# A change to a kernel

A Trainium2 kernel in Tile for eight cores. Each change is traced through the code before it is run; then its result is given, and at the end why.

## The inputs

From the reference program:

~~~python
D_MODEL = 1024
BATCH = 1
SEQ = 1024
DEPTH = 1
GRID_W = 64
N_ATT_HEADS = 8
ATT_HEAD_DIM = 64
D_ATT = N_ATT_HEADS * ATT_HEAD_DIM
WIN_H_MAX = 8
WIN_W = 16
Q_BLOCK_W = 16
KV_BLOCK_W = Q_BLOCK_W + WIN_W
N_COL_BLOCKS = GRID_W // Q_BLOCK_W
D_REC = D_MODEL
N_REC_BLOCKS = 16
REC_BLOCK = D_REC // N_REC_BLOCKS
CONV_W = 4
LRU_C = 8.0
N_DIR = 2
D_FF = 4 * D_MODEL
EPS = 1e-6
D_IN = 3 * D_ATT + 2 * D_REC + 2 * D_MODEL
SPLITS = [int(v) for v in np.cumsum([D_ATT, D_ATT, D_ATT, D_REC, D_REC, D_MODEL])]
kernel_name = "hybrid_natten_rglru_gated_encoder"
_drawn_inputs = setup_float32
def setup_float32(seed: int = 0) -> dict:
    key = jax.random.key(0)
    ks = jax.random.split(key, 20)
    f32 = jnp.float32
    nrm = lambda k, shape, fan_in: jax.random.normal(k, shape, f32) * (fan_in ** -0.5)
    x = jax.random.normal(ks[0], (BATCH, SEQ, D_MODEL), f32)
    ln1_g = 1.0 + 0.05 * jax.random.normal(ks[1], (DEPTH, D_MODEL), f32)
    w_in = nrm(ks[2], (DEPTH, D_MODEL, D_IN), D_MODEL)
    b_in = 0.02 * jax.random.normal(ks[3], (DEPTH, D_IN), f32)
    rpb = 0.02 * jax.random.normal(ks[4], (DEPTH, N_ATT_HEADS, 2 * WIN_H_MAX - 1, 2 * WIN_W - 1), f32)
    w_att_o = nrm(ks[5], (DEPTH, D_ATT, D_MODEL), D_ATT)
    conv_w = nrm(ks[6], (DEPTH, CONV_W, D_REC), CONV_W)
    conv_b = 0.02 * jax.random.normal(ks[7], (DEPTH, D_REC), f32)
    w_rg_a = nrm(ks[8], (DEPTH, N_DIR, N_REC_BLOCKS, REC_BLOCK, REC_BLOCK), REC_BLOCK)
    b_rg_a = 0.02 * jax.random.normal(ks[9], (DEPTH, N_DIR, D_REC), f32)
    w_rg_i = nrm(ks[10], (DEPTH, N_DIR, N_REC_BLOCKS, REC_BLOCK, REC_BLOCK), REC_BLOCK)
    b_rg_i = 0.02 * jax.random.normal(ks[11], (DEPTH, N_DIR, D_REC), f32)
    a_c = jax.random.uniform(ks[12], (DEPTH, N_DIR, D_REC), f32, 0.9, 0.999)
    a0 = a_c ** (1.0 / LRU_C)
    lru_lambda = jnp.log(a0) - jnp.log1p(-a0)
    w_rec_o = nrm(ks[13], (DEPTH, D_REC, D_MODEL), D_REC)
    w_out = nrm(ks[14], (DEPTH, D_MODEL, D_MODEL), D_MODEL)
    ln2_g = 1.0 + 0.05 * jax.random.normal(ks[15], (DEPTH, D_MODEL), f32)
    w_ff1 = nrm(ks[16], (DEPTH, D_MODEL, D_FF), D_MODEL)
    w_ff2 = nrm(ks[17], (DEPTH, D_FF, D_MODEL), D_FF)
    lnf_g = 1.0 + 0.05 * jax.random.normal(ks[18], (D_MODEL,), f32)
    return {"x": x, "ln1_g": ln1_g, "w_in": w_in, "b_in": b_in, "rpb": rpb,
            "w_att_o": w_att_o, "conv_w": conv_w, "conv_b": conv_b,
            "w_rg_a": w_rg_a, "b_rg_a": b_rg_a, "w_rg_i": w_rg_i, "b_rg_i": b_rg_i,
            "lru_lambda": lru_lambda, "w_rec_o": w_rec_o, "w_out": w_out,
            "ln2_g": ln2_g, "w_ff1": w_ff1, "w_ff2": w_ff2, "lnf_g": lnf_g}
def setup_float32(seed=0):
    import zlib
    import numpy as np
    out = dict(_drawn_inputs(seed))
    spreads = {}
    factors = {'rpb': 37.053, 'b_rg_a': 34.065, 'b_rg_i': 25.203}
    for name, (base, spread) in spreads.items():
        noise = np.random.default_rng([zlib.crc32(name.encode()), seed]).standard_normal(out[name].shape)
        drawn = base * np.exp(spread * noise) if base else spread * noise
        out[name] = __import__('jax').numpy.asarray(drawn.astype(out[name].dtype))
    for name, factor in factors.items():
        out[name] = (out[name] * factor).astype(out[name].dtype)
    return out
def setup_inputs():
    return {k: jnp.asarray(v).astype(jnp.bfloat16) for k, v in setup_float32(0).items()}
~~~

## The kernel

This version passes the check below.

~~~python
import concourse.bass as bass
from concourse import mybir
from concourse.masks import make_identity
from concourse.replica_groups import get_cc_xor_peer_info
BF = mybir.dt.bfloat16
F32 = mybir.dt.float32
AF = mybir.ActivationFunctionType
OP = mybir.AluOpType
AX = mybir.AxisListType
C8 = ("core_a", "core_b", "hbm")
EPS = 1e-6
KP = ((0, 1), (1, 3), (3, 5), (5, 8))
NC = 4
NEG = -1e30
def input_shard_spec():
    return {
        "x": (None, C8, None),
        "rpb": (None, C8, None, None),
        "conv_w": (None, None, C8),
        "conv_b": (None, C8),
        "w_rg_a": (None, None, C8, None, None),
        "b_rg_a": (None, None, C8),
        "w_rg_i": (None, None, C8, None, None),
        "b_rg_i": (None, None, C8),
        "lru_lambda": (None, None, C8),
        "w_ff1": (None, None, "hbm"),
        "w_ff2": (None, "hbm", None),
    }
def kernel(tc, ins, outs):
    nc = tc.nc
    G = [list(range(8))]
    V, S, T, P = nc.vector, nc.scalar, nc.tensor, nc.gpsimd
    import contextlib
    es = contextlib.ExitStack()
    with es:
        es.enter_context(tc.manual_schedule())
        wp = es.enter_context(tc.sbuf_pool(name="wp", bufs=1))
        wm = es.enter_context(tc.sbuf_pool(name="wm", bufs=1))
        keep = es.enter_context(tc.sbuf_pool(name="keep", bufs=1))
        psum = es.enter_context(tc.psum_pool(name="psum", bufs=4))
        dram = es.enter_context(tc.tile_pool(name="dram", bufs=1, space=bass.MemoryType.DRAM))
        ph1 = tc.sbuf_pool(name="ph1", bufs=1)
        p1 = ph1.__enter__()
        def bank(name):
            return psum.tile([128, 512], F32, tag="bank", name=name)
        def scbank(name):
            return psum.tile([128, 512], F32, tag="sc", bufs=4, name=name)
        def after(inst, other):
            tc.add_manual_dep(inst.ins, other.ins.name,
                              mybir.DependencyInfo(mybir.DependencyClass.Sync, mybir.DependencyReason.DATA),
                              reason="weight load pacing")
        attR = keep.tile([128, 8, 64], BF, name="attR")
        recR = keep.tile([128, 8, 128], BF, name="recR")
        gaR = keep.tile([128, 8, 128], BF, name="gaR")
        grR = keep.tile([128, 8, 128], BF, name="grR")
        xs = keep.tile([128, 1024], BF, name="xs")
        ident = keep.tile([128, 128], BF, name="ident")
        ident2 = keep.tile([128, 128], BF, name="ident2")
        cols = keep.tile([128, 48], F32, name="cols")
        halfc = keep.tile([128, 48], F32, name="halfc")
        ssq = keep.tile([128, 12], F32, name="ssq")
        epst = keep.tile([128, 1], F32, name="epst")
        quart = keep.tile([128, 1], F32, name="quart")
        bq8 = keep.tile([128, 1], F32, name="bq8")
        sp = keep.tile([128, 4, 2], F32, name="sp")
        n4 = keep.tile([128, 2], F32, name="n4")
        sm = keep.tile([128, 8, 4], F32, name="sm")
        fin = keep.tile([128, 16], F32, name="fin")
        pair = keep.tile([128, 64], F32, name="pair")
        quad = keep.tile([128, 128], F32, name="quad")
        rows1 = p1.tile([8, 128], BF, name="rows1")
        rows = p1.tile([48, 128], BF, name="rows")
        diagr = p1.tile([128, 128], BF, name="diagr")
        junk = p1.tile([128, 1024], BF, name="junk")
        zero = p1.tile([128, 512], BF, name="zero")
        hown = p1.tile([128, 8, 128], BF, name="hown")
        diag = p1.tile([128, 4, 128], BF, name="diag")
        wg = p1.tile([128, 4, 128], BF, name="wg")
        wqk = p1.tile([128, 8, 2, 64], BF, name="wqk")
        wv = p1.tile([128, 8, 64], BF, name="wv")
        vTs = p1.tile([128, 4, 8, 32], BF, name="vTs")
        wp2 = p1.tile([128, 1024], F32, name="wp2")
        upad = p1.tile([128, 1028], BF, name="upad")
        bias_ = [p1.tile([128, 1552], BF, name=f"bias{h}") for h in range(2)]
        bias = [b[:, 0:1536].rearrange("p (n k) -> p n k", n=4) for b in bias_]
        qT = p1.tile([64, 1024], BF, name="qT")
        kT = p1.tile([64, 1024], BF, name="kT")
        vsb = p1.tile([128, 4, 4, 64], BF, name="vsb")
        prs = [p1.tile([128, 384], BF, name=f"pr{i}") for i in range(4)] + [bias_[0][:, i * 384:(i + 1) * 384] for i in range(4)]
        pTs = [p1.tile([128, 3, 128], BF, name=f"pT{i}") for i in range(4)]
        attT = p1.tile([128, 512], BF, name="attT")
        ta = [p1.tile([128, 1024], F32, name=f"ta{d}") for d in range(2)]
        ti = [p1.tile([128, 1024], BF, name=f"ti{d}") for d in range(2)]
        a2 = [p1.tile([128, 1024], F32, name=f"a2{d}") for d in range(2)]
        wu = p1.tile([128, 1024], F32, name="wu")
        uc = p1.tile([128, 1024], BF, name="uc")
        gy = p1.tile([128, 1024], BF, name="gy")
        rec = p1.tile([128, 1024], BF, name="rec")
        wi = [p1.tile([128, 8, 128], BF, name=f"wi{s}") for s in range(4)]
        hT = [p1.tile([128, 8, 128 * (b - a)], BF, name=f"hT{a}") for a, b in KP]
        gt = [junk, p1.tile([128, 1024], BF, name="gt1")]
        watt = wm.tile([128, 4, 1024], BF, name="watt", offset=0)
        wrec = wm.tile([128, 8, 1024], BF, name="wrec", offset=8192)
        wout = wm.tile([128, 8, 1024], BF, name="wout", offset=24576)
        w1 = [wp.tile([128, 8, 512], BF, name=f"w1_{m}") for m in range(4)]
        tb = dram.tile([4, 16, 15, 32], BF, name="tb")
        neg = rec[0:64, 0:480]
        V.memset(neg, NEG)
        V.memset(epst[:], EPS)
        V.memset(rows[:], 0.0)
        V.memset(zero[:], 0.0)
        V.memset(quart[:], 0.25)
        V.memset(upad[:, 0:2], 0.0)
        V.memset(upad[:, 1026:1028], 0.0)
        nc.scalar.dma_start(out=xs[:], in_=ins["x"][0])
        nc.scalar.dma_start(out=rows1[:], in_=ins["ln1_g"][0].rearrange("(a c) -> a c", c=128))
        pid = nc.sync.partition_id()
        make_identity(nc, ident[:])
        S.activation(fin[:, 0:1], epst[:], AF.Sqrt)
        w_in = ins["w_in"][0].rearrange("(k p) c -> p k c", p=128)
        w_big = w_in[:, :, 1536:5632].rearrange("p k (s c) -> p k s c", s=4)
        w_qkv = w_in[:, :, 0:1536].rearrange("p k (s c) -> p k s c", s=3)
        b_in = ins["b_in"]
        bqkv = b_in[:, 0:1536].rearrange("o (s c) -> o s c", s=3)
        nc.sync.dma_start(out=wi[0][:], in_=w_big[:, :, 0, bass.ds(pid * 128, 128)])
        nc.gpsimd.dma_start(out=tb[:].rearrange("n c d k -> (n c) (d k)"), in_=neg)
        nc.sync.dma_start(out=rows[1:5, :], in_=b_in[0, 1536:5632].rearrange("(s c) -> s c", s=4)[:, bass.ds(pid * 128, 128)])
        nc.sync.dma_start(out=rows[0:1, :].rearrange("o (s c) -> o s c", s=2), in_=bqkv[:, 0:2, bass.ds(pid * 64, 64)])
        nc.sync.dma_start(out=rows[32:33, :].rearrange("o (s c) -> o s c", s=2),
                          in_=bqkv[:, 2, bass.ds(pid * 64, 64)].unsqueeze(1).broadcast_to([1, 2, 64]))
        for s in range(2):
            nc.sync.dma_start(out=wqk[:, :, s, :], in_=w_qkv[:, :, s, bass.ds(pid * 64, 64)])
        nc.gpsimd.dma_start(out=rows[14:16, :], in_=ins["lru_lambda"][0])
        nc.gpsimd.dma_start(out=rows[24:32, :], in_=ins["ln2_g"][0].rearrange("(a c) -> a c", c=128))
        nc.gpsimd.dma_start(out=rows[5:9, :], in_=ins["conv_w"][0])
        nc.gpsimd.dma_start(out=rows[9:10, :], in_=ins["conv_b"][:])
        nc.gpsimd.dma_start(out=rows[10:12, :], in_=ins["b_rg_a"][0])
        nc.gpsimd.dma_start(out=rows[12:14, :], in_=ins["b_rg_i"][0])
        tap = tb[:]
        rp = ins["rpb"][0, 0]
        def tbap(off, dims):
            return bass.AP(tensor=tap.tensor, offset=tap.offset + off, ap=dims)
        def rpap(off, dims):
            return bass.AP(tensor=rp.tensor, offset=rp.offset + off, ap=dims)
        CS, NS = 480, 7680
        for n in (1, 2):
            nc.sync.dma_start(out=tbap(n * NS, [[CS + 1, 16], [32, 15], [1, 16]]),
                              in_=rpap(7, [[0, 16], [31, 15], [1, 16]]))
        nc.sync.dma_start(out=tbap(0, [[32, 15], [CS, 8], [1, 16]]),
                          in_=rpap(15, [[31, 15], [-1, 8], [1, 16]]))
        nc.sync.dma_start(out=tbap(8 * CS, [[CS + 1, 8], [32, 15], [1, 16]]),
                          in_=rpap(7, [[0, 8], [31, 15], [1, 16]]))
        nc.sync.dma_start(out=tbap(3 * NS + 8, [[CS + 1, 8], [32, 15], [1, 16]]),
                          in_=rpap(7, [[0, 8], [31, 15], [1, 16]]))
        nc.sync.dma_start(out=tbap(8 * CS + 3 * NS + 16, [[32, 15], [CS, 8], [1, 16]]),
                          in_=rpap(7, [[31, 15], [-1, 8], [1, 16]]))
        wb = scbank("warm")
        for _ in range(9):
            T.matmul(wb[:], zero[:, 0:128], zero[:], start=True, stop=True)
        S.activation(junk[:, 0:512], xs[:, 0:512], AF.Square, accum_out=ssq[:, 0:1])
        V.scalar_tensor_tensor(hown[:, 4:8, :].rearrange("p a b -> p (a b)"), xs[:, 512:1024], 1.0, xs[:, 512:1024],
                               OP.mult, OP.mult, accum_out=ssq[:, 7:8])
        V.tensor_tensor(ssq[:, 0:1], ssq[:, 0:1], ssq[:, 7:8], OP.add)
        S.activation(ssq[:, 1:2], ssq[:, 0:1], AF.Sqrt, scale=1.0 / 1024, bias=epst[:])
        pst1 = psum.tile([128, 8], BF, tag="sc", bufs=4, name="pst1")
        T.transpose(pst1[:], rows1[:], ident[0:8, 0:8])
        V.reciprocal(ssq[:, 2:3], ssq[:, 1:2])
        V.tensor_scalar(diagr[:], ident[:], ssq[:, 2:3], None, OP.mult)
        V.tensor_copy(cols[:, 16:24], pst1[:])
        ccm = tc.collective(
            replica_groups=G, sems=8,
            shared_outs=[t[:] for t in hT] + [attR[:], recR[:], gaR[:], grR[:]])
        cc = ccm.__enter__()
        for j, (a, b) in enumerate(KP):
            ph = psum.tile([128, b - a, 128], F32, tag="sc", bufs=4, name=f"ph{j}")
            for k in range(a, b):
                T.matmul(ph[:, k - a, :], xs[:, k * 128:(k + 1) * 128], diagr[:], start=True, stop=True)
            V.tensor_tensor(hown[:, a:b, :], ph[:],
                            cols[:, 16 + a:16 + b].unsqueeze(2).broadcast_to([128, b - a, 128]), OP.mult)
            inc = cc.remote_dma_broadcast_einops(
                hT[j][:], hown[:, a:b, :].rearrange("p k f -> p (k f)"),
                remote_sem=cc.sems[j], repeat="R p f -> S p R f")
        gathered = cc.last_trigger
        P.memset(wg[:], 0.0)
        for b in range(2):
            for gi, nm in enumerate(("w_rg_a", "w_rg_i")):
                nc.gpsimd.dma_start(
                    out=wg[b * 64:(b + 1) * 64, 2 * gi:2 * gi + 2, b * 64:(b + 1) * 64],
                    in_=ins[nm][0][:, b].rearrange("d c e -> c d e"),
                )
        V.memset(bias_[0][:], NEG)
        V.memset(bias_[1][:], NEG)
        def bload(h):
            for rl in range(8):
                R = 8 * h + rl
                rs = min(max(R - 4, 0), 8)
                k0, d0 = rs - 4 * h, rs - R + 7
                bl = (nc.scalar if h == 0 and rl % 2 else nc.gpsimd).dma_start(
                    out=bias[h][(7 - rl) * 16:(8 - rl) * 16, :, k0 * 32:(k0 + 8) * 32],
                    in_=tap[:, :, d0:d0 + 8, :].rearrange("n c d k -> c n (d k)"),
                )
            return bl
        pst = psum.tile([128, 48], BF, tag="sc", bufs=4, name="pst")
        T.transpose(pst[:], rows[:], ident[0:48, 0:48])
        V.tensor_copy(cols[:, 0:16], pst[:, 0:16])
        V.tensor_copy(cols[:, 24:48], pst[:, 24:48])
        V.tensor_scalar(halfc[:, 0:16], cols[:, 0:16], 0.5, None, OP.mult)
        V.tensor_scalar(bq8[:], cols[:, 0:1], 0.125, None, OP.mult)
        lam = cols[:, 14:16]
        V.tensor_scalar(sp[:, 0], lam, -1.0, 0.0, OP.mult, OP.max)
        V.scalar_tensor_tensor(sp[:, 1], lam, -1.0, lam, OP.mult, OP.min)
        for j in range(4):
            V.tensor_scalar(diag[:, j, :], ident[:], cols[:, 5 + j:6 + j], None, OP.mult)
        S.activation(sp[:, 1], sp[:, 1], AF.Exp)
        S.activation(sp[:, 2], sp[:, 1], AF.Ln, bias=1.0)
        V.tensor_tensor(sp[:, 3], sp[:, 0], sp[:, 2], OP.add)
        V.tensor_scalar(n4[:], sp[:, 3], -4.0, None, OP.mult)
        S.activation(fin[:, 1:2], epst[:], AF.Tanh)
        wb2 = scbank("warm2")
        for _ in range(5):
            T.matmul(wb2[:], zero[:, 0:128], zero[:], start=True, stop=True)
        bias0 = bload(0)
        bload(1)
        P.tensor_scalar(ident2[:], ident[:], 2.0, None, OP.mult)
        P.tensor_tensor(pair[:], ident[:, 0:64], ident[:, 64:128], OP.add)
        for q in range(4):
            P.tensor_tensor(quad[:, q * 32:(q + 1) * 32], pair[:, 0:32], pair[:, 32:64], OP.add)
        for j in range(4):
            cc.wait_inc(cc.sems[j], inc, acquire=[hT[j][:]])
        def hblk(k, r):
            j = [a <= k < b for a, b in KP].index(True)
            kk = k - KP[j][0]
            return hT[j][:, r, kk * 128:(kk + 1) * 128]
        def zmm(ps, w, k, n):
            return T.matmul(ps[:].rearrange("p (a b) -> p a b", a=4), w, hblk(k, slice(4 * n, 4 * n + 4)),
                            start=(k == 0), stop=(k == 7))
        Ms = [lambda k: wi[0][:, k, :], lambda k: wqk[:, k].rearrange("p s c -> p (s c)")]
        zps = [[bank(f"z{m}{n}") for n in range(2)] for m in range(2)]
        for a, b in KP:
            for m in range(2):
                for n in range(2):
                    for k in range(a, b):
                        zmm(zps[m][n], Ms[m](k), k, n)
        stream = []
        def ld(out, in_, extra=None):
            d = nc.sync.dma_start(out=out, in_=in_)
            if len(stream) >= 4:
                after(d, stream[-4])
            if extra is not None:
                after(d, extra)
            stream.append(d)
            return d
        ld(wv[:], w_qkv[:, :, 2, bass.ds(pid * 64, 64)], gathered)
        for s in range(1, 4):
            ld(wi[s][:], w_big[:, :, s, bass.ds(pid * 128, 128)], bias0 if s == 2 else None)
        for t, nm, kt in ((watt, "w_att_o", 4), (wrec, "w_rec_o", 8), (wout, "w_out", 8)):
            v = ins[nm][0].rearrange("(k p) c -> p k c", p=128)
            for k in range(kt):
                ld(t[:, k], v[:, k])
        v1 = ins["w_ff1"][0].rearrange("(k p) c -> p k c", p=128)
        for m in range(2):
            for kq in range(4):
                ld(w1[m][:, 2 * kq:2 * kq + 2], v1[:, 2 * kq:2 * kq + 2, m * 512:(m + 1) * 512])
        for n in range(2):
            V.tensor_scalar(upad[:, 2 + n * 512:2 + (n + 1) * 512], zps[0][n][:], cols[:, 1:2], None, OP.add)
        for n in range(2):
            sl = slice(n * 512, (n + 1) * 512)
            S.activation(qT[:, sl].rearrange("p (m r c) -> p r m c", m=4, r=8)[:, ::-1],
                         zps[1][n][0:64, :].rearrange("p (r m c) -> p r m c", r=8, m=4), AF.Identity, bias=bq8[0:64], scale=0.125)
            S.activation(kT[:, sl], zps[1][n][64:128, :], AF.Identity, bias=cols[64:128, 0:1])
        for n in range(2):
            cb = bank(f"cv{n}")
            for j in range(4):
                T.matmul(cb[:], diag[:, j, :], upad[:, n * 512 + j:n * 512 + j + 512], start=(j == 0), stop=(j == 3))
            V.tensor_scalar(uc[:, n * 512:(n + 1) * 512], cb[:], cols[:, 9:10], None, OP.add)
        vps = scbank("vT")
        def vproj(ks):
            for k in ks:
                for n in range(2):
                    T.matmul(vps[n * 64:(n + 1) * 64, :].rearrange("p (a b) -> p a b", a=4), wv[:, k, :],
                             hblk(k, slice(4 * n, 4 * n + 4)),
                             start=(k == 0), stop=(k == 7), tile_position=(0, n * 64))
        cstart = [0, 8, 24, 32]
        sc = {}
        def scores(i):
            h, n = divmod(i, 4)
            sc[i] = scbank(f"sc{i}")
            c0 = cstart[n]
            T.matmul(sc[i][:, 0:384], ident[:], bias[h][:, n, :], start=True, stop=False)
            kv = kT[:].rearrange("p (r c) -> p r c", c=64)[:, 4 * h:4 * h + 12, c0:c0 + 32]
            T.matmul(sc[i][:, 0:384].rearrange("p (a b) -> p a b", b=32), qT[:, i * 128:(i + 1) * 128], kv, start=False, stop=True)
        def rmax(i):
            V.tensor_reduce(sm[:, i, 0:1], sc[i][:, 0:384], AX.X, OP.max, negate=True)
        def expo(i):
            S.activation(prs[i][:], sc[i][:, 0:384], AF.Exp, bias=sm[:, i, 0:1], accum_out=sm[:, i, 1:2])
        def norm(i):
            V.reciprocal(sm[:, i, 2:3], sm[:, i, 1:2])
            V.tensor_scalar(prs[i][:], prs[i][:], sm[:, i, 2:3], None, OP.mult)
        avs = {}
        def pv(i0):
            h, n0 = divmod(i0, 4)
            if n0 == 0:
                avs[h] = scbank(f"av{h}")
            for t in range(3):
                for n in (n0, n0 + 1):
                    T.matmul(avs[h][(n % 2) * 64:(n % 2 + 1) * 64, (n // 2) * 128:(n // 2 + 1) * 128],
                             vsb[:, h + t, n, :], pTs[n][:, t, :],
                             start=(t == 0), stop=(t == 2), tile_position=(0, (n % 2) * 64))
        def attout(h):
            S.activation(
                attT[:, h * 256:(h + 1) * 256].rearrange("p (r n c) -> p n r c", r=8, n=2)[:, :, ::-1],
                avs[h][:, 0:256].rearrange("p (n r c) -> p n r c", n=2, r=8), AF.Identity, bias=cols[:, 32:33])
        gps = {}
        def gmm(gi, d, n):
            gp = gps[gi, d, n] = bank(f"g{gi}{d}{n}")
            T.matmul(gp[:], wg[:, 2 * gi + d, :], uc[:, n * 512:(n + 1) * 512], start=True, stop=True)
        def gact(gi, d):
            for n in range(2):
                S.activation((ta, ti)[gi][d][:, n * 512:(n + 1) * 512], gps[gi, d, n][:], AF.Tanh,
                             bias=halfc[:, 10 + 2 * gi + d:11 + 2 * gi + d], scale=0.5)
        def gated(d):
            P.tensor_tensor(wp2[:], ti[d][:], uc[:], OP.mult)
            P.tensor_tensor(ti[d][:], wp2[:], uc[:], OP.add)
        def zhalf(w, n, name, get=bank):
            ps = get(name)
            for k in range(8):
                zmm(ps, w[:, k, :], k, n)
            return ps
        def square(d):
            V.tensor_scalar(ta[d][:], ta[d][:], 1.0, None, OP.min)
            V.tensor_tensor(a2[d][:], ta[d][:], ta[d][:], OP.mult)
        hdir = [rec, ti[1]]
        def rmul(d):
            V.tensor_tensor(wu[:], ti[d][:], a2[d][:], OP.mult)
        def rscan(d):
            if d == 0:
                V.tensor_tensor_scan(hdir[d][:], ta[d][:], wu[:], 0.0, OP.mult, OP.add)
            else:
                V.tensor_tensor_scan(hdir[d][:, ::-1], ta[d][:, ::-1], wu[:, ::-1], 0.0, OP.mult, OP.add)
        def ptr(i):
            ptp[i] = psum.tile([128, 3, 128], BF, tag="sc", bufs=4, name=f"ptp{i}")
            for t in range(3):
                T.transpose(ptp[i][:, t, :], prs[i][:, t * 128:(t + 1) * 128], ident[:])
        def ptc(i):
            S.copy(pTs[i % 4][:], ptp[i][:])
        ptp = {}
        def decay(d):
            S.activation(ta[d][:], ta[d][:], AF.Exp, bias=n4[:, d:d + 1], scale=n4[:, d:d + 1])
        def sqrtm(d):
            S.activation(a2[d][:], a2[d][:], AF.Sqrt, bias=quart[:], scale=-0.25)
        def gate_out(g, n, ps, col):
            S.activation(g[:, n * 512:(n + 1) * 512], ps[:], AF.Tanh, bias=halfc[:, col:col + 1], scale=0.5)
        vproj(range(0, 3))
        gmm(0, 0, 0)
        vproj(range(3, 4))
        gmm(0, 0, 1)
        gmm(1, 0, 0)
        gmm(1, 0, 1)
        gact(0, 0)
        decay(0)
        gact(1, 0)
        gated(0)
        vproj(range(4, 8))
        vv = vps[:].rearrange("p (r c) -> p r c", c=64)
        V.tensor_copy(vTs[:, 0::3].rearrange("p n r c -> p r n c"), vv.rearrange("p r (n c) -> p r n c", n=2))
        for n in (1, 2):
            V.tensor_copy(vTs[:, n], vv[:, :, cstart[n]:cstart[n] + 32])
        for n in range(2):
            gmm(0, 1, n)
        gact(0, 1)
        decay(1)
        scores(0)
        scores(1)
        for n in range(2):
            gmm(1, 1, n)
        gact(1, 1)
        gated(1)
        square(0)
        rmax(0)
        rmax(1)
        vtp = [psum.tile([128, 2, 4, 64], BF, tag="bank", name=f"vtp{b}") for b in range(2)]
        for gl in range(2):
            for n in range(4):
                for b in range(2):
                    T.transpose(vtp[b][:, gl, n, :],
                                vTs[b * 64:(b + 1) * 64, n, gl * 4:gl * 4 + 4, :].rearrange("p r c -> p (r c)"),
                                ident[b * 64:(b + 1) * 64, b * 64:(b + 1) * 64])
        expo(0)
        expo(1)
        scores(2)
        scores(3)
        rmax(2)
        rmax(3)
        expo(2)
        expo(3)
        for b in range(2):
            V.tensor_copy(vsb[:, 2 * b:2 * b + 2], vtp[b][:])
        square(1)
        for d in range(2):
            sqrtm(d)
        yps = [zhalf(wi[1], 0, "zy0")]
        for i in range(4):
            norm(i)
        for i in range(4, 8):
            scores(i)
            rmax(i)
            expo(i)
        rmul(0)
        rscan(0)
        yps.append(zhalf(wi[1], 1, "zy1"))
        gap = [zhalf(wi[2], 0, "zga0")]
        for i in range(4):
            ptr(i)
            ptc(i)
        for i in range(4, 8):
            norm(i)
        rmul(1)
        rscan(1)
        gap.append(zhalf(wi[2], 1, "zga1"))
        for n in range(2):
            S.activation(gy[:, n * 512:(n + 1) * 512], yps[n][:], AF.Gelu_apprx_tanh, bias=cols[:, 2:3])
        for n in range(2):
            gate_out(gt[0], n, gap[n], 3)
        gr0 = zhalf(wi[3], 0, "zgr0", scbank)
        gate_out(gt[1], 0, gr0, 4)
        for i in (0, 2):
            pv(i)
        attout(0)
        V.tensor_tensor(rec[:], rec[:], ti[1][:], OP.add)
        V.tensor_tensor(rec[:], rec[:], gy[:], OP.mult)
        for i in range(4, 8):
            ptr(i)
            ptc(i)
        gr1 = zhalf(wi[3], 1, "zgr1")
        gate_out(gt[1], 1, gr1, 4)
        for i in (4, 6):
            pv(i)
        attout(1)
        def a2a(dst, src, sem):
            return cc.remote_dma_broadcast_einops(
                dst[:], src[:].rearrange("p (s f) -> p s f", s=8), remote_sem=cc.sems[sem],
                rearrange="R p S f -> S p R f")
        i6 = a2a(gaR, gt[0], 6)
        i4 = a2a(recR, rec, 4)
        i7 = a2a(grR, gt[1], 7)
        i5 = a2a(attR, attT, 5)
        for m in range(2, 4):
            for kq in range(4):
                ld(w1[m][:, 2 * kq:2 * kq + 2], v1[:, 2 * kq:2 * kq + 2, m * 512:(m + 1) * 512],
                   cc.last_trigger if (m, kq) == (2, 0) else None)
        cc.wait_inc(cc.sems[4], i4, acquire=[recR[:]])
        cc.wait_inc(cc.sems[6], i6, acquire=[gaR[:]])
        cc.wait_inc(cc.sems[7], i7, acquire=[grR[:]])
        cc.wait_inc(cc.sems[5], i5, acquire=[attR[:]])
        ccm.__exit__(None, None, None)
        ph1.__exit__(None, None, None)
        p2 = es.enter_context(tc.sbuf_pool(name="p2", bufs=1, reuse_waits="tile"))
        w2 = [p2.tile([128, 4, 1024], BF, name=f"w2_{g}") for g in range(4)]
        lnq = p2.tile([128, 256], BF, name="lnq")
        attK = p2.tile([128, 4, 128], BF, name="attK")
        mix = p2.tile([128, 8, 128], BF, name="mix")
        t1 = [p2.tile([128, 256], F32, name=f"t1{g}") for g in range(4)]
        t2 = [p2.tile([128, 256], F32, name=f"t2{g}") for g in range(2)]
        x2 = p2.tile([128, NC, 256], F32, name="x2")
        x2b = p2.tile([128, NC, 256], BF, name="x2b")
        x2T = p2.tile([128, 8, 128], BF, name="x2T")
        junk2 = p2.tile([128, NC, 256], BF, name="junk2")
        act = p2.tile([128, 16, 128], BF, name="act")
        actp = p2.tile([128, 16, 128], BF, name="actp")
        x2Tp = p2.tile([128, 8, 128], BF, name="x2Tp")
        pps = p2.tile([128, NC, 256], BF, name="pps")
        ppr = p2.tile([128, NC, 256], BF, name="ppr")
        allow = p2.tile([128, 8, 1024], BF, name="allo")
        minew = p2.tile([128, 1024], BF, name="mine")
        allo = [allow[32 * c:32 * c + 32] for c in range(NC)]
        mine = [minew[32 * c:32 * c + 32] for c in range(NC)]
        y = p2.tile([128, NC, 256], F32, name="y")
        yl = p2.tile([128, NC, 256], F32, name="yl")
        ob = p2.tile([128, NC, 256], BF, name="ob")
        c2m = tc.collective(replica_groups=G, shared_outs=[allow[:]] + [x2Tp[:], ppr[:]], sems=7)
        c2 = c2m.__enter__()
        def swap(dst, src, sem):
            for arm in tc.SwitchCoreId([mybir.EngineType.Pool], n=128):
                peer = get_cc_xor_peer_info(arm.logical, 1, node_id_4=arm.node_id_4)
                back = get_cc_xor_peer_info(arm.logical ^ 1, 1, node_id_4=arm.node_id_4)
                c2.remote_dma(dst, src, remote_sem=sem, pid=peer.peer_pid,
                              routing_id=peer.peer_routing_id, dma_engine_mask=peer.peer_dma_mask)
                c2.wait_inc(sem, bin(back.peer_dma_mask).count("1"), acquire=[dst])
        rls = [p2.tile([128, 512], BF, name=f"rl{i}") for i in range(2)]
        v2 = ins["w_ff2"][0].rearrange("(k p) c -> p k c", p=128)
        for g in range(4):
            for k in range(4):
                ld(w2[g][:, k], v2[:, 4 * g + k])
        for n in range(4):
            ld(lnq[n * 32:(n + 1) * 32], ins["lnf_g"][n * 256:(n + 1) * 256].unsqueeze(0).broadcast_to([32, 256]))
        ar = attR[:].rearrange("p (k b) f -> p k b f", b=2)
        kr = attK[:].rearrange("p k (x n c) -> p k x n c", x=4, n=2)
        po = [bank(f"po{c}")[:, 0:256] for c in range(NC)]
        def chunk(ps, lhsT, rhs, c, start, stop):
            for n in range(4):
                T.matmul(ps[n * 32:(n + 1) * 32], lhsT[:, c * 32:(c + 1) * 32], rhs[:, n * 256:(n + 1) * 256],
                         start=start, stop=stop, tile_position=(0, n * 32))
        for c in range(2):
            chunk(po[c], ident2[:], xs[:], c, True, False)
        for g in range(4):
            yr = scbank(f"yr{g}")
            for m in (2 * g, 2 * g + 1):
                for k in range(8):
                    T.matmul(yr[:, (m % 2) * 128:(m % 2 + 1) * 128], wrec[:, k, m * 128:(m + 1) * 128], recR[:, k, :],
                             start=(k == 0), stop=(k == 7))
            V.scalar_tensor_tensor(t1[g][:], grR[:, 2 * g:2 * g + 2].rearrange("p a b -> p (a b)"), 1.0,
                                   yr[:, 0:256], OP.add, OP.mult)
            if g == 1:
                for hp in range(2):
                    for n in range(2):
                        V.tensor_copy(kr[hp * 64:(hp + 1) * 64, :, :, n, :],
                                      ar[n * 64:(n + 1) * 64, :, hp, :].rearrange("p k (x c) -> p k x c", c=16))
        for g in range(4):
            ya = scbank(f"ya{g}")
            for m in (2 * g, 2 * g + 1):
                for k in range(4):
                    T.matmul(ya[:, (m % 2) * 128:(m % 2 + 1) * 128], watt[:, k, m * 128:(m + 1) * 128], attK[:, k, :],
                             start=(k == 0), stop=(k == 3))
            V.scalar_tensor_tensor(t2[g % 2][:], gaR[:, 2 * g:2 * g + 2].rearrange("p a b -> p (a b)"), 1.0,
                                   ya[:, 0:256], OP.add, OP.mult)
            V.tensor_tensor(mix[:, 2 * g:2 * g + 2].rearrange("p a b -> p (a b)"), t1[g][:], t2[g % 2][:], OP.add)
        def x2head(c):
            S.activation(x2b[:, c], po[c], AF.Copy, scale=0.5)
        def x2trans(c):
            px = psum.tile([128, 2, 128], BF, tag="sc", bufs=4, name=f"px{c}")
            for q in range(2):
                T.transpose(px[:, q, :], x2b[:, c, q * 128:(q + 1) * 128], ident[:])
            V.tensor_tensor(x2T[:].rearrange("p (n c) t -> p c n t", n=4)[:, :, :, c * 32:(c + 1) * 32],
                            px[:].rearrange("p c (n t) -> p c n t", n=4),
                            cols[:, 24:32].rearrange("p (n c) -> p c n", n=4).unsqueeze(3).broadcast_to([128, 2, 4, 32]),
                            OP.mult)
        for ks in (range(0, 6), range(6, 8)):
            for c in range(2):
                for k in ks:
                    chunk(po[c], mix[:, k, :], wout[:, k, :], c, False, k == 7)
        x2head(0)
        x2head(1)
        for c in (2, 3):
            chunk(po[c], ident2[:], xs[:], c, True, False)
            for k in range(8):
                chunk(po[c], mix[:, k, :], wout[:, k, :], c, False, k == 7)
            x2head(c)
            if c == 2:
                x2trans(0)
                x2trans(1)
        x2trans(2)
        for c in range(2):
            V.tensor_scalar(x2[:, c], po[c], 0.5, None, OP.mult)
        fb0 = [bank(f"f0{g}") for g in range(2)]
        def ff1_part(g, tok):
            for mi in range(4):
                for k in range(8):
                    T.matmul(fb0[g][:, mi * 128 + tok.start:mi * 128 + tok.stop], w1[g][:, k, mi * 128:(mi + 1) * 128],
                             x2T[:, k, tok], start=(k == 0), stop=(k == 7))
        ff1_part(0, slice(0, 64))
        x2trans(3)
        ff1_part(1, slice(0, 64))
        ff1_part(0, slice(64, 128))
        ff1_part(1, slice(64, 128))
        swap(x2Tp[:], x2T[:], c2.sems[4])
        for c in range(2, 4):
            V.tensor_scalar(x2[:, c], po[c], 0.5, None, OP.mult)
        for c in range(NC):
            S.activation(junk2[:, c], x2[:, c], AF.Square, accum_out=ssq[:, 3 + c:4 + c])
        korder = range(8)
        for who, (xt, at) in enumerate(((x2T, act), (x2Tp, actp))):
            for mg in range(4):
                fb = fb0[mg] if who == 0 and mg < 2 else bank(f"f{who}{mg}")
                for mi in range(0 if who == 0 and mg < 2 else 4):
                    for k in korder:
                        T.matmul(fb[:, mi * 128:(mi + 1) * 128], w1[mg][:, k, mi * 128:(mi + 1) * 128], xt[:, k, :],
                                 start=(k == 0), stop=(k == 7))
                rl_ = rls[mg % 2]
                S.activation(rl_[:], fb[:], AF.Relu)
                V.tensor_tensor(at[:, 4 * mg:4 * mg + 4].rearrange("p a b -> p (a b)"), rl_[:], rl_[:], OP.mult)
                if who == 0 and mg == 1:
                    psq = scbank("psq")
                    T.matmul(psq[:, 0:4], quad[:], ssq[:, 3:7], start=True, stop=True)
                    V.tensor_scalar(fin[:, 4:8], psq[:, 0:4], 1.0 / 1024, EPS, OP.mult, OP.add)
                    V.reciprocal(fin[:, 8:12], fin[:, 4:8])
        for c in range(NC):
            pp = bank(f"pp{c}")[:, 0:256]
            for k in range(16):
                chunk(pp, actp[:, k, :], w2[k // 4][:, k % 4, :], c, k == 0, k == 15)
            S.copy(pps[:, c], pp)
            if c % 2:
                swap(ppr[:, c - 1:c + 1], pps[:, c - 1:c + 1], c2.sems[5 + c // 2])
        def finish(c):
            psf = scbank(f"psf{c}")
            T.matmul(psf[:, 0:1], quad[:], ssq[:, 8 + c:9 + c], start=True, stop=True)
            S.activation(fin[:, c:c + 1], psf[:, 0:1], AF.Sqrt, scale=1.0 / 1024, bias=epst[:])
            V.reciprocal(fin[:, 12 + c:13 + c], fin[:, c:c + 1])
            V.tensor_scalar(ob[:, c], yl[:, c], fin[:, 12 + c:13 + c], None, OP.mult)
            for arm in tc.SwitchCoreId([mybir.EngineType.Pool], n=128):
                r = arm.logical % 8
                if r == 0:
                    total = 0
                    for q in range(1, 8):
                        peer = get_cc_xor_peer_info(arm.logical + q, q, node_id_4=arm.node_id_4)
                        total += bin(peer.peer_dma_mask).count("1")
                    c2.wait_inc(c2.sems[c], total * 4, acquire=[allo[c]])
                else:
                    peer = get_cc_xor_peer_info(arm.logical, r, node_id_4=arm.node_id_4)
                    for n in range(4):
                        c2.remote_dma(allo[c][:, r, n * 256:(n + 1) * 256], ob[n * 32:(n + 1) * 32, c],
                                      remote_sem=c2.sems[c], pid=peer.peer_pid,
                                      routing_id=peer.peer_routing_id, dma_engine_mask=peer.peer_dma_mask)
            for n in range(4):
                P.tensor_copy(mine[c][:, n * 256:(n + 1) * 256], ob[n * 32:(n + 1) * 32, c])
            orow = outs[0][0].rearrange("(r c t) w -> c t r w", r=8, c=NC)[c]
            with tc.If(pid == 0):
                nc.sync.dma_start(out=orow[:, 0], in_=mine[c])
                nc.sync.dma_start(out=orow[:, 1:8], in_=allo[c][:, 1:8])
        S.activation(fin[:, 0:1], epst[:], AF.Sqrt)
        for c in range(NC):
            V.scalar_tensor_tensor(x2[:, c], ppr[:, c], fin[:, 8 + c:9 + c], x2[:, c], OP.mult, OP.add)
            pf = bank(f"pf{c}")[:, 0:256]
            for k in range(16):
                chunk(pf, act[:, k, :], w2[k // 4][:, k % 4, :], c, k == 0, k == 15)
                if c and k == 10:
                    finish(c - 1)
            V.scalar_tensor_tensor(y[:, c], pf, fin[:, 8 + c:9 + c], x2[:, c], OP.mult, OP.add)
            S.activation(junk2[:, c], y[:, c], AF.Square, accum_out=ssq[:, 8 + c:9 + c])
            V.tensor_tensor(yl[:, c], y[:, c], lnq[:], OP.mult)
        finish(3)
        c2m.__exit__(None, None, None)
~~~

## The check

Each version is built for the chip and then run in the instruction-level simulator with its race detector on. The run must end, and the outputs must be finite and agree with the reference within bounds. A version can fail by a data race, a semaphore race, a deadlock, NaN or inf, wrong values, a read of memory that it has not written, or a refusal by the build. The simulator fills memory that was never written with NaN and refuses most reads of bytes that still belong to an earlier tile. Tile gives a tile its slot at its first write; tiles of one tag take their slots in the order in which the code first writes them, while other ready work may be reordered; a deadlock over slots is found when the kernel is built.

## Change 1, to the kernel above

~~~diff
--- before.py
+++ after.py
@@ -83,8 +83,8 @@
         upad = p1.tile([128, 1028], BF, name="upad")
         bias_ = [p1.tile([128, 1552], BF, name=f"bias{h}") for h in range(2)]
         bias = [b[:, 0:1536].rearrange("p (n k) -> p n k", n=4) for b in bias_]
-        qT = p1.tile([64, 1024], BF, name="qT")
-        kT = p1.tile([64, 1024], BF, name="kT")
+        qT = p1.tile([128, 1024], BF, name="qT")
+        kT = p1.tile([128, 1024], BF, name="kT")
         vsb = p1.tile([128, 4, 4, 64], BF, name="vsb")
         prs = [p1.tile([128, 384], BF, name=f"pr{i}") for i in range(4)] + [bias_[0][:, i * 384:(i + 1) * 384] for i in range(4)]
         pTs = [p1.tile([128, 3, 128], BF, name=f"pT{i}") for i in range(4)]
@@ -265,9 +265,12 @@
             V.tensor_scalar(upad[:, 2 + n * 512:2 + (n + 1) * 512], zps[0][n][:], cols[:, 1:2], None, OP.add)
         for n in range(2):
             sl = slice(n * 512, (n + 1) * 512)
-            S.activation(qT[:, sl].rearrange("p (m r c) -> p r m c", m=4, r=8)[:, ::-1],
-                         zps[1][n][0:64, :].rearrange("p (r m c) -> p r m c", r=8, m=4), AF.Identity, bias=bq8[0:64], scale=0.125)
-            S.activation(kT[:, sl], zps[1][n][64:128, :], AF.Identity, bias=cols[64:128, 0:1])
+            for par in range(2):
+                S.activation(qT[par * 64:(par + 1) * 64, sl].rearrange("p (m r c) -> p r m c", m=4, r=8)[:, ::-1, par::2],
+                             zps[1][n][0:64, :].rearrange("p (r m c) -> p r m c", r=8, m=4)[:, :, par::2], AF.Identity,
+                             bias=bq8[0:64], scale=0.125)
+            S.activation(kT[0:64, sl], zps[1][n][64:128, :], AF.Identity, bias=cols[64:128, 0:1])
+            V.tensor_scalar(kT[64:128, sl], zps[1][n][64:128, :], cols[64:128, 0:1], None, OP.add)
         for n in range(2):
             cb = bank(f"cv{n}")
             for j in range(4):
@@ -282,13 +285,18 @@
                              start=(k == 0), stop=(k == 7), tile_position=(0, n * 64))
         cstart = [0, 8, 24, 32]
         sc = {}
-        def scores(i):
-            h, n = divmod(i, 4)
-            sc[i] = scbank(f"sc{i}")
-            c0 = cstart[n]
-            T.matmul(sc[i][:, 0:384], ident[:], bias[h][:, n, :], start=True, stop=False)
-            kv = kT[:].rearrange("p (r c) -> p r c", c=64)[:, 4 * h:4 * h + 12, c0:c0 + 32]
-            T.matmul(sc[i][:, 0:384].rearrange("p (a b) -> p a b", b=32), qT[:, i * 128:(i + 1) * 128], kv, start=False, stop=True)
+        def scores(i0):
+            for i in (i0, i0 + 1):
+                h, n = divmod(i, 4)
+                sc[i] = scbank(f"sc{i}")
+                T.matmul(sc[i][:, 0:384], ident[:], bias[h][:, n, :], start=True, stop=False)
+            for i in (i0, i0 + 1):
+                h, n = divmod(i, 4)
+                c0 = cstart[n]
+                d = slice((n % 2) * 64, (n % 2 + 1) * 64)
+                kv = kT[d].rearrange("p (r c) -> p r c", c=64)[:, 4 * h:4 * h + 12, c0:c0 + 32]
+                T.matmul(sc[i][:, 0:384].rearrange("p (a b) -> p a b", b=32), qT[d, i * 128:(i + 1) * 128], kv,
+                         start=False, stop=True)
         def rmax(i):
             V.tensor_reduce(sm[:, i, 0:1], sc[i][:, 0:384], AX.X, OP.max, negate=True)
         def expo(i):
@@ -338,7 +346,7 @@
             else:
                 V.tensor_tensor_scan(hdir[d][:, ::-1], ta[d][:, ::-1], wu[:, ::-1], 0.0, OP.mult, OP.add)
         def ptr(i):
-            ptp[i] = psum.tile([128, 3, 128], BF, tag="sc", bufs=4, name=f"ptp{i}")
+            ptp[i] = psum.tile([128, 3, 128], BF, tag="sc" if i < 6 else "bank", bufs=4, name=f"ptp{i}")
             for t in range(3):
                 T.transpose(ptp[i][:, t, :], prs[i][:, t * 128:(t + 1) * 128], ident[:])
         def ptc(i):
@@ -370,7 +378,6 @@
         gact(0, 1)
         decay(1)
         scores(0)
-        scores(1)
         for n in range(2):
             gmm(1, 1, n)
         gact(1, 1)
@@ -388,7 +395,6 @@
         expo(0)
         expo(1)
         scores(2)
-        scores(3)
         rmax(2)
         rmax(3)
         expo(2)
@@ -402,7 +408,8 @@
         for i in range(4):
             norm(i)
         for i in range(4, 8):
-            scores(i)
+            if i % 2 == 0:
+                scores(i)
             rmax(i)
             expo(i)
         rmul(0)
@@ -413,7 +420,7 @@
             ptr(i)
             ptc(i)
         for i in range(4, 8):
-            norm(i)
+            P.tensor_scalar(prs[i][:], prs[i][:], sm[:, i, 1:2], None, OP.divide)
         rmul(1)
         rscan(1)
         gap.append(zhalf(wi[2], 1, "zga1"))
@@ -534,7 +541,7 @@
                             px[:].rearrange("p c (n t) -> p c n t", n=4),
                             cols[:, 24:32].rearrange("p (n c) -> p c n", n=4).unsqueeze(3).broadcast_to([128, 2, 4, 32]),
                             OP.mult)
-        for ks in (range(0, 6), range(6, 8)):
+        for ks in (range(0, 4), range(4, 6), range(6, 8)):
             for c in range(2):
                 for k in ks:
                     chunk(po[c], mix[:, k, :], wout[:, k, :], c, False, k == 7)
@@ -548,9 +555,9 @@
             if c == 2:
                 x2trans(0)
                 x2trans(1)
-        x2trans(2)
         for c in range(2):
             V.tensor_scalar(x2[:, c], po[c], 0.5, None, OP.mult)
+        x2trans(2)
         fb0 = [bank(f"f0{g}") for g in range(2)]
         def ff1_part(g, tok):
             for mi in range(4):
~~~

### Trace

1. The diff, hunk by hunk.
 - `qT`, `kT`: shape 64 to 128 partitions in pool `p1`.
 - Projection evacuation: `qT` written by two ACT instructions per `n`, each taking alternate `m` blocks to one partition half; `kT[0:64]` by ACT; `kT[64:128]` by a new `V.tensor_scalar`. All read `zps[1][n]` (tag `bank`).
 - `scores(i0)`: now handles two tiles; two bias matmuls, then two K=64 matmuls, the odd one on partitions 64 to 127.
 - `ptr`: `ptp6`, `ptp7` move from tag `sc` to tag `bank`.
 - `scores(1)`, `scores(3)` removed; the loop calls `scores` only for even `i`.
 - `norm(i)` for i = 4..7 becomes a Pool `tensor_scalar` with `OP.divide` by `sm[:, i, 1:2]`.
 - `ks` ranges split 0-4, 4-6, 6-8.
 - `x2trans(2)` moves below two Vector reads of `po[0]`, `po[1]`.

2. Space. Per partition `qT` and `kT` keep 1024 x 2 = 2048 bytes each. Only the partition count changes, and a tile with fewer partitions reserves the same bytes on all 128. No growth.

3. Is every `qT` byte that is read also written, in the right half? The view `"p (m r c) -> p r m c"` has dims p, r, m, c. `[:, ::-1, par::2]` reverses r and takes m = 0, 2 for par 0 and m = 1, 3 for par 1. The source view has the same dims and `[:, :, par::2]` takes the same m; both sides are 64 x 8 x 2 x 16. Column of block (n, m) is n*512 + m*128, that is i*128 with i = 4n + m. The reader uses `d = slice((n % 2) * 64, ...)` with its `n` equal to m. i = 0: rows 0-63, columns 0-127, written by par 0. i = 5: h = 1, n = 1, rows 64-127, columns 640-767, written by the second `n` pass with par 1. i = 7: rows 64-127, columns 896-1023, also par 1. The unwritten halves (even blocks in 64-127, odd blocks in 0-63) are never named by `qT[d, ...]`. Closed by the `d` slice.

4. Are the operands legal and the bias right? The par 1 activation reads PSUM partitions 0-63 and writes 64-127, both starts multiples of 64; `bias=bq8[0:64]` follows the input partitions and the q channels. For k, `cols[:, 0]` came from `rows[0]`, whose upper 64 entries are the k bias, so `cols[64:128, 0:1]` suits `zps[1][n][64:128]`. Vector takes one PSUM tensor, an fp32 pointer scalar and a bf16 SBUF output, all starting at partition 64. Both halves of `kT` therefore hold z + b over all 1024 columns.

5. Could ACT and Vector read bank `z1n` at once? The Trainium skill's PSUM page counts read against read from two engines on the same bank and quadrant as a collision, and partitions 64-127 are read by both. `zps[1][n]` is one tile, and same-bank accesses of two engines within a tensor are serialized automatically. No raw semaphore or critical section surrounds these lines, so the pair is ordered.

6. Scores on TensorE. For `scores(0)`: bias to sc0 with `start=True`, bias to sc1 with `start=True`, then q0k0 to sc0 and q1k1 to sc1 with `start=False`. The two groups lie in different banks, so neither start clears the other's written bits; each second matmul adds to its bias over all 384 columns. The contraction is 64 rows on both operands: `qT[d]` and `kT[d]` start at the same partition, 0 or 64. Output is M = 128 at partition 0.

7. Is the row tile at 64 a PSUM hazard? The Trainium skill's PSUM page forbids different row tiles writing one bank at the same time. q0k0 (rows 0-63) and q1k1 (rows 64-127) are in flight together but target sc0 and sc1, two live tiles and so two banks. Within sc1, the bias matmul uses all 128 rows, which include the rows q1k1 needs, so they do not sit in disjoint row groups running side by side. No `tile_position` is given; the row position follows the operand's start partition, and the kernel's `vTs[b * 64:...]` transposes with b = 1 already use this form. The suspicion closes on separate banks.

8. Slots of tag `sc`, four of them (a to d). In order of first write: warm a, pst1 b, ph0 c, ph1 d, ph2 a, ph3 b, pst c, warm2 d, vT a, sc0 b, sc1 c, sc2 d, sc3 a, sc4 b, sc5 c, sc6 d, sc7 a. sc0 and sc1 follow ph3 and pst, both read much earlier. sc3 needs vT released: the `vTs` copies precede `scores(0)`. sc4, sc5 are both first written in `scores(4)` and need `expo(0)`, `expo(1)`, already issued. sc6, sc7 in `scores(6)` need `expo(2)`, `expo(3)`; also issued. Then ptp0-3 take b, c, d, a after `expo(4..7)`. zgr0 b, av0 c, ptp4 d, ptp5 a, av1 b after `gate_out(gt[1], 0, gr0)`. yr0 takes c after `attout(0)`. No allocation waits on a later line.

9. Slots of tag `bank`: z00 0, z01 1, z10 2, z11 3, cv0 0, cv1 1, then eight g tiles ending at 1, vtp0 2, vtp1 3, zy0 0, zy1 1, zga0 2, zga1 3. g000 waits for the ACT and the new Vector reads of z10, issued above it. Now ptp6 0 needs zy0's `gy` activation and ptp7 1 needs zy1's, both before the i = 4..7 transposes. zgr1 2 needs `gate_out(gt[0], 0, ...)`, earlier. po0 3, po1 0 after `ptc(6)`, po2 1 after `ptc(7)`, po3 2 after zgr1's gate. A ptp tile is 3 x 128 x 2 = 768 bytes, inside 2 KiB. No cycle, and eight banks stay the total.

10. Moved calls. `rmax(0)` and `rmax(1)` come after `scores(0)`, which fills `sc[0]` and `sc[1]`; `rmax(5)` reads `sc[5]` made at i = 4, and `rmax(7)` reads `sc[7]` made at i = 6. `expo(4)` writes `bias_[0][:, 0:384]`, last read by the bias matmul of sc0; tiles 4-7 read `bias[1]`. The overwrite is a tracked write after read.

11. Pool divide. `prs[4..7]` are slices of `bias_[0]` in SBUF, `sm[:, i, 1:2]` is fp32 SBUF written by `expo(i)`'s accumulator, so Pool touches no PSUM. ACT to Pool to TensorE are tracked dependencies. `sm[:, i, 2:3]` is not written for these tiles and nothing else reads it. The sum includes exp(0) = 1, so no division by zero; x / s equals the former x * (1/s) within rounding. Whether Pool's `tensor_scalar` accepts `OP.divide` is the one thing the Trainium skill does not say; the operand is an ordinary pointer scalar. Pool order: `gated(1)` comes before, the `a2a` sends after, and the divides wait only on `expo`; no cycle.

12. `ks` split. k runs 0..7 for each c with `start=False` and stop at k = 7; the groups for c = 0 and 1 are in separate banks, started by the `ident2` chunks. Only interleaving alters.

13. `x2trans(2)` later. Its inputs come from `x2head(2)`. Vector now reads po0, po1 first, both finished by then, which also frees the slots for f00 and f01 sooner. `ff1_part(0, slice(0, 64))` needs tokens from c = 0, 1 only, written by `x2trans(0)` and `x2trans(1)`. px0..px3 are first written in the same order.

14. Weighing. No slot cycle, unordered pair, unwritten read or index mismatch was found. The riskiest new access is the odd score matmul on `qT[64:128]`; it is closed by the par 1 write, the Vector write of `kT[64:128]` and the separate banks sc0 and sc1. A residual doubt is a build refusal of Pool's divide. The forecast is a pass.

Verdict before the run: it passes the check (chance of passing: 84 in 100).

### Result

The version was refused by the build.

~~~text
AssertionError: tensor_scalar on nc.gpsimd: op0=divide and op1=bypass must each be one of bypass, add, subtract, mult, max, min, is_equal, is_gt, is_ge, is_le, is_lt, the Pool engine's TENSOR_SCALAR op set (neuron-cc: NCC_IXCG966 "Instruction engine check failed (Pool)"; a bit-vector op pair is a Vector-engine-only form there, NCC_IBIR766). not_equal and the bit-vector ops run on nc.vector.tensor_scalar; divide, pow, mod and abs_max on neither engine's tensor_scalar
~~~

## Trying a fix

Step 11 of the trace left exactly this point open, and step 14 kept it as a residual doubt. The message's op0=divide is the OP.divide in `P.tensor_scalar(prs[i][:], prs[i][:], sm[:, i, 1:2], None, OP.divide)`. The list includes mult and says neither engine's tensor_scalar takes divide, so Vector's `reciprocal` must supply the factor for Pool.

~~~diff
--- before.py
+++ after.py
@@ -421,5 +421,6 @@
             ptc(i)
         for i in range(4, 8):
-            P.tensor_scalar(prs[i][:], prs[i][:], sm[:, i, 1:2], None, OP.divide)
+            V.reciprocal(sm[:, i, 2:3], sm[:, i, 1:2])
+            P.tensor_scalar(prs[i][:], prs[i][:], sm[:, i, 2:3], None, OP.mult)
         rmul(1)
         rscan(1)
~~~

`mult` is in the printed Pool list, and Pool already runs it on `ident2`. The four reciprocals follow `expo(4)` to `expo(7)` and write `sm[:, i, 2:3]`, which Pool then reads as an fp32 SBUF scalar; Tile orders both edges. No tile or slot is added, and the values match the former `norm`. The remaining risk is a second fault hidden by the build refusal, in the half-partition score writes or the `ptp6` and `ptp7` slots. A pass is the likelier outcome. Chance of passing: 88 in 100.

The patched version passed the check.

The run confirms that the build accepts Pool's `OP.mult` with a pointer scalar and that the version passes the check; it was not run on a chip. The patch cures the fault. The scaling of tiles 4 to 7 stays on Pool, but the change gives up the one-instruction divide: Vector keeps four `reciprocal` calls, and each multiply waits for one. No other printed line uses `OP.divide`. The half-partition writes among the try's remaining risks are those of `qT` and `kT`; each score matmul reads half the partitions but writes all 128. The change's other hunks passed together, so none is proven alone.

## Why change 1 failed

The deciding rule is the build's: an engine's `tensor_scalar` takes only the ALU ops of that engine's set. It comes from the message. Moving the refused line to Vector unchanged would not have built either. Before the change `norm(i)` kept these tiles within the rule, because it took a reciprocal first and then multiplied by it.

On a chip. The build refuses this version, so no program exists and nothing reaches a chip.

The trace in hindsight. Step 11 asked the deciding question and left it unanswered. Beside it stand only the words "the operand is an ordinary pointer scalar", after checks of memory, dtype, ordering and arithmetic. None of these says which ALU ops the engine takes. Step 14 went wrong: it kept the op as "a residual doubt", named another access as riskiest and forecast a pass.

The printed code gave a sign: every other `tensor_scalar` in the kernel, on Vector or Pool, uses mult, add, max or min, and `norm` spends a separate `V.reciprocal` to avoid dividing. Divide was the only new ALU op in the diff and had no support in the passing code, so it deserved more of the verdict's weight. The sign alone does not prove refusal; the engine's op set does.

The slot lists of steps 8 and 9 recount correctly, and the patched version passed with those slots unchanged. The runs showed no second fault.

To carry over. When a change moves an elementwise step to Pool or gives `tensor_scalar` a new ALU op, check that op against the engine's set for that instruction: divide is in neither Pool's nor Vector's, while a reciprocal on Vector followed by mult is a form that builds.
